# A change to a kernel

A Trainium2 kernel in Tile for eight cores. Each change is traced through the code before it is run; then its result is given, and at the end why.

## The inputs

From the reference program:

~~~python
D_MODEL = 1024
BATCH = 1
SEQ = 1024
DEPTH = 2
GRID_W = 64
N_HEADS = 16
N_KV_HEADS = 4
HEAD_DIM = D_MODEL // N_HEADS
GROUP = N_HEADS // N_KV_HEADS
Q_BLOCK = 128
ROPE_THETA = 10000.0
ATTN_QKV = N_HEADS * HEAD_DIM + 2 * N_KV_HEADS * HEAD_DIM
GLA_HEADS = 4
GLA_DK = D_MODEL // 2 // GLA_HEADS
GLA_DV = D_MODEL // GLA_HEADS
GLA_QK = GLA_HEADS * GLA_DK
GLA_V = GLA_HEADS * GLA_DV
GATE_RANK = 16
GATE_TAU = 16.0
GLA_CHUNK = 64
GLA_IN = 2 * GLA_QK + 2 * GLA_V + 2 * GATE_RANK
D_FF = 4 * D_MODEL
N_MIXERS = 2
N_ATTN = (DEPTH + 1) // 2
N_GLA = DEPTH // 2
EPS = 1e-6
kernel_name = 'hybrid_gqa_axialrope_bigla_sqrelu'
_drawn_inputs = setup_float32
def setup_float32(seed: int = 0) -> dict:
    key = jax.random.key(0)
    ks = jax.random.split(key, 16)
    nrm = lambda k, shape, fan_in: jax.random.normal(k, shape, jnp.float32) * (fan_in ** -0.5)
    gain = lambda k, shape: 1.0 + 0.05 * jax.random.normal(k, shape, jnp.float32)
    return {
        'x': jax.random.normal(ks[0], (BATCH, SEQ, D_MODEL), jnp.float32),
        'norm_mix': gain(ks[1], (DEPTH, D_MODEL)),
        'norm_mlp': gain(ks[2], (DEPTH, D_MODEL)),
        'attn_w_qkv': nrm(ks[3], (N_ATTN, D_MODEL, ATTN_QKV), D_MODEL),
        'attn_q_norm': gain(ks[4], (N_ATTN, HEAD_DIM)),
        'attn_k_norm': gain(ks[5], (N_ATTN, HEAD_DIM)),
        'attn_w_o': nrm(ks[6], (N_ATTN, N_HEADS * HEAD_DIM, D_MODEL), N_HEADS * HEAD_DIM),
        'gla_w_in': nrm(ks[7], (N_GLA, D_MODEL, GLA_IN), D_MODEL),
        'gla_w_gate_up': nrm(ks[8], (N_GLA, 2, GATE_RANK, GLA_QK), GATE_RANK),
        'gla_b_gate': 0.1 * jax.random.normal(ks[9], (N_GLA, 2, GLA_QK), jnp.float32),
        'gla_out_norm': gain(ks[10], (N_GLA, GLA_DV)),
        'gla_w_o': nrm(ks[11], (N_GLA, GLA_V, D_MODEL), GLA_V),
        'mlp_w_in': nrm(ks[12], (DEPTH, D_MODEL, D_FF), D_MODEL),
        'mlp_w_out': nrm(ks[13], (DEPTH, D_FF, D_MODEL), D_FF),
        'final_norm': gain(ks[14], (D_MODEL,)),
    }
def setup_float32(seed=0):
    import zlib
    import numpy as np
    out = dict(_drawn_inputs(seed))
    spreads = {}
    factors = {'attn_q_norm': 8.0, 'attn_k_norm': 8.0, 'gla_b_gate': 3.001, 'gla_out_norm': 2.938}
    for name, (base, spread) in spreads.items():
        noise = np.random.default_rng([zlib.crc32(name.encode()), seed]).standard_normal(out[name].shape)
        drawn = base * np.exp(spread * noise) if base else spread * noise
        out[name] = __import__('jax').numpy.asarray(drawn.astype(out[name].dtype))
    for name, factor in factors.items():
        out[name] = (out[name] * factor).astype(out[name].dtype)
    return out
def setup_inputs():
    return {k: jnp.asarray(v).astype(jnp.bfloat16) for k, v in setup_float32(0).items()}
~~~

## The kernel

This version passes the check below. Parts that the changes do not touch are left out, as marked.

~~~python
import numpy as np
import ml_dtypes
from concourse import mybir, bass
from concourse.libnrt import PhysicalAddress, get_dma_mask_from_physical, logical_to_physical_core_id
AF = mybir.ActivationFunctionType
OP = mybir.AluOpType
AX = mybir.AxisListType
ET = mybir.EngineType
F32 = mybir.dt.float32
BF = mybir.dt.bfloat16
F16 = mybir.dt.float16
GROUPS = [list(range(8))]
EPS = 1e-6
NBF = ml_dtypes.bfloat16
def input_shard_spec():
    return {"x": (None, ("core_a", "core_b", "hbm"), None)}
def _peers(arm):
    me = arm.logical % 8
    base = arm.logical - me
    out = []
    for r in range(8):
        ph = logical_to_physical_core_id(base + r, arm.node_id_4, trn_type="TRN2")
        out.append((r, PhysicalAddress.from_phys(ph), get_dma_mask_from_physical(arm.pa.phys, ph)))
    return me, out
def _tables():
    t = {}
    eye = np.eye(128, dtype=np.float32)
    perm = np.zeros((128, 128), np.float32)
    sgn = np.zeros(128, np.float32)
    for d in range(128):
        e = d + 16 if (d % 32) < 16 else d - 16
        perm[e, d] = 1.0
        sgn[d] = -1.0 if (d % 32) < 16 else 1.0
    blk = np.zeros((128, 128), np.float32)
    blk[:64, :64] = 1 / 64
# ... lines 36 to 40 left out
    for c in range(8):
        pos = c * 128 + np.arange(128)
        p = np.where(isrow[:, None], (pos // 64)[None, :], (pos % 64)[None, :]).astype(np.float32)
        ang = (p * inv[d % 16][:, None]).astype(np.float32)
        rope[c, :, :128] = np.cos(ang)
        rope[c, :, 128:] = np.sin(ang) * sgn[:, None]
    t["rope"] = rope.reshape(1024, 256)
    e64 = np.zeros((128, 128), np.float32)
# ... lines 49 to 51 left out
    t["c16"] = np.concatenate([eye, perm, e64, e0, eye * (-1 / 64)], axis=1).astype(np.float16)
    j = np.arange(128)[:, None]
    c = np.arange(128)[None, :]
    same = (j // 64) == (c // 64)
    s = 1 / 16
# ... lines 57 to 70 left out
    m = np.zeros((8, 8, 8, 2), np.float32)
    for me in range(8):
        for src in range(8):
            for jj in range(8):
                if src < jj < me:
                    m[me, src, jj, 0] = 1
                if me < jj < src:
                    m[me, src, jj, 1] = 1
    own = np.where(np.eye(8) > 0, -1e4, 0.0).astype(np.float32)
    m = np.concatenate([m.reshape(8, 128), own], axis=1)
    t["segm"] = np.repeat(m.reshape(8, 1, 136), 128, axis=1).reshape(1024, 136).astype(np.float32)
    return t
def kernel(tc, ins, outs):
    nc = tc.nc
    V, S, T, G = nc.vector, nc.scalar, nc.tensor, nc.gpsimd
# ... lines 86 to 91 left out
    wp = tc.alloc_tile_pool(name="wp", bufs=12)
    cp = tc.alloc_tile_pool(name="cp", bufs=1)
    pp = tc.alloc_tile_pool(name="pp", bufs=1, space=bass.MemoryType.PSUM)
    ppa = tc.alloc_tile_pool(name="ppa", bufs=1, space=bass.MemoryType.PSUM)
    def psA(dt=F32, shape=(128, 1024)):
        return ppa.tile(list(shape), dt, tag="A", name="psA", bufs=2)
    def psB(dt=F32, shape=(128, 512)):
        return pp.tile(list(shape), dt, tag="B", name="psB", bufs=4)
    def ct(shape, dt, name, bufs=1):
        return cp.tile(list(shape), dt, name=name, tag=name, bufs=bufs)
    wdma = []
    gates = {}
    DEPTH = 2
    def after(i, j):
        tc.add_manual_dep(i, j.name, mybir.DependencyInfo(mybir.DependencyClass.Sync, mybir.DependencyReason.DATA),
                          reason="order")
    def behind(i, j):
        tc.add_manual_dep(i, j.name, mybir.DependencyInfo(mybir.DependencyClass.NoSync, mybir.DependencyReason.DATA),
                          reason="order")
    def load_w(src):
        t = wp.tile([128, 4096], BF, tag="w", name="w")
        a, n = src.shape[1], src.shape[2]
        v = t[:, : a * n].rearrange("p (a n) -> p a n", a=a)
        i = nc.sync.dma_start(out=v, in_=src).ins
        if len(wdma) >= DEPTH:
            after(i, wdma[-DEPTH])
        if len(wdma) in gates:
            after(i, gates.pop(len(wdma)))
        wdma.append(i)
        return v
    def bc(ap, n):
        return ap.unsqueeze(1).to_broadcast([128, n, ap.shape[-1]])
    ap_ = tc.alloc_tile_pool(name="ap", bufs=1)
    def at(shape, dt, name, bufs=1):
        return ap_.tile(list(shape), dt, name=name, tag=name, bufs=bufs)
    xin = ct([128, 1024], BF, "xin")
# ... lines 128 to 148 left out
    ident = cbf[:, 0:128]
    blk64 = cbf[:, 128:256]
    onesm = cbf[:, 256:384]
# ... lines 152 to 158 left out
    V.memset(epsT[:], EPS)
    def rsqrt(dst, src, tmp, scale=1.0):
        S.activation(tmp, src, AF.Ln, bias=epsT[0:src.shape[0]], scale=scale)
        S.activation(dst, tmp, AF.Exp, scale=-0.5)
    def norm_bc(sq, ps, name):
        for k in range(8):
            T.matmul(ps[:, 0:128], lhsT=onesm, rhs=sq[:, k, :], start=(k == 0), stop=(k == 7))
        tmp = ct([128, 128], F32, "rtmp")
        r = ct([128, 128], F32, name)
        rsqrt(r[:], ps[:, 0:128], tmp[:])
        return r
# ... lines 170 to 174 left out
    V.tensor_scalar(xr[:], xin[:], ss[:, 2:3], None, OP.mult)
    def scaled(hg, src, g):
        for k in range(8):
            G.tensor_scalar(hg[:, k, :], src[:, k, :], g[:, k:k + 1], 0.0, OP.mult, OP.add)
    def outp(acc, w2, src, k0, k1):
        if k1 < 8:
            order = [(d, k) for k in range(k0, k1) for d in range(8)]
        else:
            order = [(d, k) for d in range(8) for k in range(k0, k1)]
        for d, k in order:
            T.matmul(acc[d // 4][:, d % 4, :], lhsT=w2[d // 4][:, k, (d % 4) * 128:(d % 4 + 1) * 128], rhs=src[:, k, :],
                     start=(k == 0 and d % 4 == 0), stop=(k == 7 and d % 4 == 3))
    def residual(acc, hprev, hg, g, hname):
        xg = ct([128, 8, 128], BF, "xg")
        for k in range(8):
            V.scalar_tensor_tensor(xg[:, k, :], acc[k // 4][:, k % 4, :], g[:, k:k + 1], hg[:, k, :], OP.mult, OP.add)
        h = ct([128, 8, 128], F32, hname)
        sq = ct([128, 8, 128], BF, "sq")
        for i in range(2):
            V.tensor_add(h[:, i * 4:i * 4 + 4, :], acc[i][:], hprev[:, i * 4:i * 4 + 4, :])
            S.activation(sq[:, i * 4:i * 4 + 4, :], h[:, i * 4:i * 4 + 4, :], AF.Square)
        return xg, h, sq
# ... lines 197 to 210 left out
    kvall = at([128, 8, 516], F16, "kvall")
    def gain_cols(dst, src, n):
        gps = psB()
        T.matmul(gps[:, 0:n], lhsT=src, rhs=ident[0:n, 0:n], start=True, stop=True)
        V.tensor_copy(dst, gps[:, 0:n])
    warm = at([128, 512], BF, "warm")
    V.memset(warm[:], 1.0)
    def warmup(n):
        wps = psA()
        for i in range(n):
            T.matmul(wps[:, 0:512], lhsT=warm[:, 0:128], rhs=warm[:], start=True, stop=True)
    ENG = {ET.PE, ET.DVE, ET.Activation, ET.Pool}
# ... lines 223 to 230 left out
    def kzero(g):
        lo = 64 if g % 2 == 0 else 0
        G.memset(kaug[g][lo:lo + 64, :], 0.0)
        G.memset(kaug[g][lo:lo + 1, :], 64.0)
# ... lines 235 to 244 left out
    def gains():
        gain_cols(gq[:], qkn[:, :], 2)
        V.tensor_copy(gTb[:], gq[:])
        gpp = psB()
        T.matmul(gpp[:, 0:2], lhsT=perm16, rhs=gTb[:], start=True, stop=True)
        V.tensor_copy(gp2[:], gpp[:, 0:2])
    def gain_tabs(i):
        V.tensor_scalar(rt[:, i, 0, :], rope[:, 0:128], gq[:, i:i + 1], None, OP.mult)
        V.tensor_scalar(rt[:, i, 1, :], rope[:, 128:256], gp2[:, i:i + 1], None, OP.mult)
    def x_transp():
        for k in (0, 2, 4, 6):
            tp = psB(BF, (128, 2, 128))
            for kk in range(2):
                T.transpose(tp[:, kk, :], xin[:, (k + kk) * 128:(k + kk + 1) * 128], ident)
            S.copy(xT[:, k:k + 2, :], tp[:])
    v3 = lambda a: a.rearrange("p (n t) -> p n t", t=128)
    def rope_a(P, n):
        w = n * 128
        sq = at([128, 512], BF, "rsq", 2)
        qc = at([128, 512], F16, "rqc", 2)
        S.activation(sq[:, :w], P, AF.Square)
        (S.copy if n == 4 else V.tensor_copy)(qc[:, :w], P)
        return sq, qc
    def rope_mm(sq, qc, n, wide=False):
        w = n * 128
        if wide:
            both = psA()
            ms, mp = both[:, 0:512], both[:, 512:1024]
        else:
            ms, mp = psB(), psB()
        T.matmul(ms[:, 0:w], lhsT=blk64, rhs=sq[:, :w], start=True, stop=True)
        T.matmul(mp[:, 0:w], lhsT=perm16, rhs=qc[:, :w], start=True, stop=True)
        return ms, mp
    def rope_b(ms, n):
        w = n * 128
        tmp = at([128, 512], F32, "rtm", 2)
        rr = at([128, 512], F32, "rrr", 2)
        rsqrt(rr[:, :w], ms[:, 0:w], tmp[:, :w])
        return rr
    def rope_t1(qc, n, which):
        w = n * 128
        t1 = at([128, 512], F32, "rt1", 2)
        (G if n == 4 else V).tensor_mul(v3(t1[:, :w]), v3(qc[:, :w]), bc(rt[:, which, 0, :], n))
        return t1
    def rope_t2(mp, n, which):
        w = n * 128
        t2 = at([128, 512], F32, "rt2", 2)
        V.tensor_mul(v3(t2[:, :w]), v3(mp[:, 0:w]), bc(rt[:, which, 1, :], n))
        return t2
    def kmm(j):
        for k in range(8):
            T.matmul(kps[:, j, :], lhsT=w_k_[:, k, j * 128:(j + 1) * 128], rhs=xnT[:, k, :],
                     start=(k == 0), stop=(k == 7))
    def vmm(k0, k1):
        for k in range(k0, k1):
            T.matmul(vps_[:], lhsT=xnT[:, k, :], rhs=w_v_[:, k, :], start=(k == 0), stop=(k == 7))
# ... lines 301 to 318 left out
    def q_w(t, k, eng):
        o, i = (w_qp[t][:, k, :].rearrange("p (i u d) -> p u i d", i=4, u=2),
                w_q[t][:, k, :].rearrange("p (u i d) -> p u i d", u=2, i=4))
        (S.copy if eng is S else eng.tensor_copy)(o, i)
    gain_tabs(0)
    with tc.collective(replica_groups=GROUPS, shared_outs=[kvall[:]], sems=1) as cc:
# ... lines 325 to 328 left out
        gates[len(wdma)] = mk
        w_q[1] = load_w(wqkv[:, :, 512:1024])
        for g in (2, 3):
            kzero(g)
        cc.wait_inc(cc.sems[0], inc, acquire=[kvall[:]])
    qsq = [None] * 2
    qmm = [None] * 2
# ... lines 336 to 339 left out
    def q_a(t, i0, i1):
        if i0 == 0:
            qp[t] = psB()
        for i in range(i0, i1):
            for k in range(8):
                T.matmul(qp[t][:, i * 128:(i + 1) * 128], lhsT=w_qp[t][:, k, i * 128:(i + 1) * 128], rhs=xnT[:, k, :],
                         start=(k == 0), stop=(k == 7))
        if i1 == 4:
            qsq[t] = rope_a(qp[t][:], 4)
    def q_b(t):
        qmm[t] = rope_mm(*qsq[t], 4, t == 1)
        qrr[t] = rope_b(qmm[t][0], 4)
        qt1[t] = rope_t1(qsq[t][1], 4, 0)
    def q_t2(t):
        qt2[t] = rope_t2(qmm[t][1], 4, 0)
    def q_add(t):
        V.tensor_add(qt1[t][:], qt1[t][:], qt2[t][:])
    def q_out(g):
        t = g // 2
        p0 = 64 * (g % 2)
        V.tensor_mul(qa[g][p0:p0 + 64].rearrange("p i t -> p (i t)"), qt1[t][p0:p0 + 64, :], qrr[t][p0:p0 + 64, :])
    def kall(g, r0, r1):
        j = g // 2
        return kvall[:, r0:r1, j * 128:(j + 1) * 128]
    def kcopy(g):
        lo = 0 if g % 2 == 0 else 64
        G.tensor_copy(kaug[g][lo:lo + 64, :].rearrange("p (r t) -> p r t", r=8), kall(g, 0, 8)[lo:lo + 64])
# ... lines 367 to 376 left out
    def warm_s():
        wps = psB()
        T.matmul(wps[:, 0:256], lhsT=warm[:, 0:128], rhs=warm[:, 0:256], start=True, stop=True)
    ot = at([128, 1024], F16, "ot")
    w_o = [load_w(ins["attn_w_o"][0].rearrange("(k p) n -> p k n", p=128)[:, :, t * 512:(t + 1) * 512]) for t in range(2)]
    def s1(g, i):
        ro = 64 if g % 2 == 0 else 0
        ps = psA()
        for hf in range(2):
            T.matmul(ps[:, hf * 512:(hf + 1) * 512], lhsT=qa[g][:, i, :], rhs=kall(g, hf * 4, hf * 4 + 4),
                     start=True, stop=True)
        V.reduce_max(mz[g % 2][:, i, ro:ro + 1], ps[:], axis=AX.X)
    def mrow(g):
        ro = 64 if g % 2 == 0 else 0
        mr = psB()
        for ii in range(4):
            T.matmul(mr[:, ii * 128:(ii + 1) * 128], lhsT=mz[g % 2][:, ii, :], rhs=identn,
                     start=True, stop=True)
        S.copy(qa[g][ro:ro + 1].rearrange("p i t -> p (i t)"), mr[ro:ro + 1, 0:512])
    pvt = {}
    def s2(g, r):
        ps = psB()
        T.matmul(ps[:], lhsT=kaug[g][:, r * 128:(r + 1) * 128], rhs=qa[g][:].rearrange("p i t -> p (i t)"),
                 start=True, stop=True)
        pt = at([128, 4, 128], F16, "pt", 4)
        S.activation(pt[:].rearrange("p a c -> p (a c)"), ps[:], AF.Exp, scale=0.125)
        return pt
    def pvm(g, r, pt):
        if r == 0:
            pvt[g] = psB(F32, (128, 4, 65))
        pv = pvt[g]
        va = kvall[:, r, 256 + g * 65:256 + (g + 1) * 65]
        for i in range(4):
            T.matmul(pv[:, i, :], lhsT=pt[:, i, :], rhs=va, start=(r == 0 and i == 0), stop=(r == 7 and i == 3))
        if r == 7:
            rec = at([128, 4], F32, "rec", 2)
            V.reciprocal(rec[:], pv[:, :, 64])
            V.tensor_mul(ot[:, g * 256:(g + 1) * 256].rearrange("p (i d) -> p i d", i=4), pv[:, :, 0:64],
                         rec[:].unsqueeze(2).to_broadcast([128, 4, 64]))
    sT = ct([128, 8, 128], F16, "sT")
    def transp(dst, src, k, idn, dt):
        tp = psB(dt, (128, 2, 128))
        for kk in range(2):
            T.transpose(tp[:, kk, :], src[:, (k + kk) * 128:(k + kk + 1) * 128], idn)
        S.copy(dst[:, k:k + 2, :], tp[:])
    def later():
        kcopy(2)
        kcopy(3)
        scaled(hgx, xT, gmlp[0])
    side = {1: [warm_s], 2: [lambda: q_a(1, 0, 2)], 3: [lambda: q_out(1), lambda: q_a(1, 2, 4), lambda: mrow(0)],
            4: [lambda: q_b(1), lambda: q_t2(1), later], 5: [lambda: q_add(1), lambda: q_out(2)], 6: [lambda: q_out(3)]}
    before = {}
    ppc_ = []
    def psC(dt=F32, shape=(128, 512)):
        return ppc_[0].tile(list(shape), dt, tag="C", name="psC", bufs=4)
    if True:
        lead = 5
        for n in range(lead):
            s1(n // 4, n % 4)
            for f in side.get(n, ()):
                f()
        pend = []
        opl = [(d, k) for k in range(6) for d in range(8)]
        def op1(d, k):
            T.matmul(acc[d // 4][:, d % 4, :], lhsT=w_o[d // 4][:, k, (d % 4) * 128:(d % 4 + 1) * 128],
                     rhs=sT[:, k, :], start=(k == 0 and d % 4 == 0), stop=False)
        for n in range(16):
            g, i = n // 4, n % 4
# ... lines 445 to 451 left out
            if m == 16:
                ppa.release()
                ppc_.append(tc.alloc_tile_pool(name="ppc", bufs=1, space=bass.MemoryType.PSUM, reuse_waits="tile"))
                acc = [psC(F32, (128, 4, 128)) for _ in range(2)]
            if i == 3 and g < 3:
                mrow(g + 1)
            for r in (2 * i, 2 * i + 1):
                pend.append((g, r, s2(g, r)))
                if len(pend) > 2:
                    pvm(*pend.pop(0))
                if g == 3:
                    for _ in range(6):
                        op1(*opl.pop(0))
            if i == 1 and g >= 1:
                transp(sT, ot, 2 * (g - 1), ident16, F16)
        while pend:
            pvm(*pend.pop(0))
        ppc = ppc_[0]
        transp(sT, ot, 6, ident16, F16)
        outp(acc, w_o, sT, 6, 8)
    front.__exit__(None, None, None)
    x1, h1, sq1 = residual(acc, xT, hgx, gmlp[0], "h1")
    ap_.release()
    def mlp(layer, xg, h, sq, last):
        win = ins["mlp_w_in"][layer].rearrange("(k p) n -> p k n", p=128)
        wout = ins["mlp_w_out"][layer].rearrange("(k p) n -> p k n", p=128)
        st = {}
        pend = []
        def outb(b, wo, hh):
            acc = st["acc"]
            def one(j, d, last_mm):
                if last:
                    T.matmul(acc[d][:], lhsT=hh[:, j, :], rhs=wo[:, j, d * 512:(d + 1) * 512],
                             start=False, stop=last_mm)
                else:
                    T.matmul(acc[d // 4][:, d % 4, :], lhsT=wo[:, j, d * 128:(d + 1) * 128], rhs=hh[:, j, :],
                             start=(b == 0 and j == 0 and d % 4 == 0), stop=last_mm)
            nd = 2 if last else 8
            if b < 7:
                for j in range(4):
                    for d in range(nd):
                        one(j, d, False)
            else:
                for d in range(nd):
                    for j in range(4):
                        one(j, d, j == 3 and (last or d % 4 == 3))
        def evac(b, wo, hp):
            t = ct([128, 4, 128], BF, "mt", 2)
            V.scalar_tensor_tensor(t[:], hp[:], 0.0, bc(st["r"][:], 4), OP.max, OP.mult)
            hh = ct([128, 4, 128], BF, "mh", 3)
            S.activation(hh[:], t[:], AF.Square)
            pend.append((b, wo, hh))
        late = []
        for b in range(8):
            wi = load_w(win[:, :, b * 512:(b + 1) * 512])
            wo = load_w(wout[:, b * 4:(b + 1) * 4, :])
            hp = psB(F32, (128, 4, 128))
            if b == 0:
                for k in range(8):
                    for j in range(4):
                        T.matmul(hp[:, j, :], lhsT=wi[:, k, j * 128:(j + 1) * 128], rhs=xg[:, k, :],
                                 start=(k == 0 and j == 0), stop=(k == 7 and j == 3))
            else:
                for j in range(4):
                    for k in range(8):
                        T.matmul(hp[:, j, :], lhsT=wi[:, k, j * 128:(j + 1) * 128], rhs=xg[:, k, :],
                                 start=(k == 0), stop=(k == 7))
            if b == 0:
                late.append((b, wo, hp))
                continue
            if b == 1:
                st["r"] = norm_bc(sq, psB(), "rm")
                evac(*late.pop())
                if last:
                    hb = ct([128, 8, 128], BF, "xin")
                    G.tensor_copy(hb[:], h[:])
                evac(b, wo, hp)
                continue
            evac(b, wo, hp)
            if b == 2:
                st["acc"] = [psC(F32, (128, 4, 128)) if not last else psC() for _ in range(2)]
                if last:
                    for k in range(8):
                        T.matmul(st["acc"][k // 4][:, (k % 4) * 128:(k % 4 + 1) * 128], lhsT=hb[:, k, :], rhs=ident,
                                 start=(k % 4 == 0), stop=False)
                outb(*pend.pop(0))
            outb(*pend.pop(0))
        outb(*pend.pop(0))
        return st["acc"]
    PE_ORDER = tc.manual_schedule(engines={mybir.EngineType.PE})
    hg1 = ct([128, 8, 128], F32, "hg1")
    scaled(hg1, h1, gmix[1])
    with PE_ORDER:
        acc = mlp(0, x1, h1, sq1, False)
    gp = tc.alloc_tile_pool(name="gp", bufs=1)
    def gt(shape, dt, name, bufs=1):
        return gp.tile(list(shape), dt, name=name, tag=name, bufs=bufs)
    gw = ins["gla_w_in"][0].rearrange("(k p) n -> p k n", p=128)
    def late_load(out, in_):
        after(nc.sync.dma_start(out=out, in_=in_).ins, wdma[-4])
    late_load(cbf[:, 384:1152], tabs["cbf"][:, 384:1152])
    wz = gt([128, 8, 64], BF, "wz")
    G.memset(wz[:], 0.0)
    for i in range(2):
        late_load(wz[:, :, i * 32:i * 32 + 16], gw[:, :, 3072 + i * 16:3088 + i * 16])
    wg = gt([64, 512], BF, "wg")
    for i in range(2):
        late_load(wg[i * 32:i * 32 + 16, :], ins["gla_w_gate_up"][0, i])
        late_load(wg[i * 32 + 16:i * 32 + 17, :], ins["gla_b_gate"][0, i:i + 1, :])
    mask = gt([128, 2, 128], BF, "mask")
    late_load(mask[:].rearrange("p a b -> p (a b)"), tabs["mask"][:, :])
    segt = gt([128, 136], F32, "segt")
    segm = segt[:, 0:128].rearrange("p (a b) -> p a b", a=8)
    late_load(segt[:], tabs["segm"][bass.ds(pid_sp * 128, 128), :])
    gout = gt([128, 256], BF, "gout")
    late_load(gout[:], ins["gla_out_norm"][0:1, :].to_broadcast([128, 256]))
    gfin = gt([128, 1024], BF, "gfin")
    late_load(gfin[:], ins["final_norm"][:].unsqueeze(0).to_broadcast([128, 1024]))
    zT = gt([64, 128], F16, "zT")
    G.memset(zT[:], 1.0)
    def proj_tok(ps, w, k0=0, k1=8):
        for k in range(k0, k1):
            T.matmul(ps, lhsT=x2[:, k, :], rhs=w[:, k, :], start=(k == 0), stop=(k == 7))
    def mm_t(w, ps, h0, h1):
        for h in range(h0, h1):
            for k in range(8):
                T.matmul(ps[:, h, :], lhsT=w[:, k, h * 128:(h + 1) * 128], rhs=x2[:, k, :],
                         start=(k == 0), stop=(k == 7))
    w_k = load_w(gw[:, :, 512:1024])
    w_v = [load_w(gw[:, :, 1024 + t * 512:1536 + t * 512]) for t in range(2)]
    w_r = [load_w(gw[:, :, 2048 + t * 512:2560 + t * 512]) for t in range(2)]
    w_qg = load_w(gw[:, :, 0:512])
    w_go = [load_w(ins["gla_w_o"][0].rearrange("(k p) n -> p k n", p=128)[:, :, t * 512:(t + 1) * 512]) for t in range(2)]
    dE = gt([128, 2, 4, 256], F32, "dE")
    dN = gt([128, 2, 4, 128], F32, "dN")
    kE = gt([128, 2, 512], F32, "kE")
    ltot = gt([128, 2, 4], F32, "ltot")
    kseg = gt([128, 2, 512], BF, "kseg")
    lg = gt([128, 2, 512], BF, "lg")
    vb = gt([128, 1024], BF, "vb")
    st = gt([128, 2, 1024], BF, "st")
    kr = gt([128, 4, 128], F32, "kr")
    qr = gt([128, 4, 128], F32, "qr")
    hg2 = ct([128, 8, 128], F32, "hg")
    rtk = gt([128, 1], F32, "rtk")
    rtkt = gt([128, 1], F32, "rtkt")
    lall = gt([128, 8, 8], F32, "lall")
    def ring(name):
        return wp.tile([128, 4096], BF, tag="w", name=name)
    st8 = [ring("st8")[:].rearrange("p (r f) -> p r f", r=8) for _ in range(2)]
    land = [ring("land")[:].rearrange("p (r f) -> p r f", r=8) for _ in range(2)]
    with tc.manual_schedule(engines={ET.PE, ET.DVE, ET.Activation, ET.Pool}):
        x2, h2, sq2 = residual(acc, h1, hg1, gmix[1], "h2")
        scaled(hg2, h2, gmlp[1])
        zp = psB()
        kp = psB()
        for k in range(8):
            T.matmul(zp[0:64, 0:128], lhsT=wz[:, k, :], rhs=x2[:, k, :], start=(k == 0), stop=(k == 7))
            proj_tok(kp[:], w_k, k, k + 1)
        r2 = norm_bc(sq2, psC(), "r2")
        rps = psC()
        for k in range(8):
            T.matmul(rps[:, 0:1], lhsT=sq2[:, k, :], rhs=onesm[:, 0:1], start=(k == 0), stop=(k == 7))
        rsqrt(rtk[:], rps[:, 0:1], rtkt[:])
        for i in range(2):
            V.tensor_mul(zT[i * 32:i * 32 + 16, :], zp[i * 32:i * 32 + 16, 0:128], r2[i * 32:i * 32 + 16, :])
        vps = [psB() for _ in range(2)]
        proj_tok(vps[0][:], w_v[0])
        V.tensor_scalar(vb[:, 0:512], vps[0][:], rtk[:], None, OP.mult)
        lps = [psC() for _ in range(2)]
        for i in range(2):
            T.matmul(lps[i][:], lhsT=zT[i * 32:i * 32 + 17, :], rhs=wg[i * 32:i * 32 + 17, :], start=True, stop=True)
        for i in range(2):
            la = gt([128, 512], F32, "la", 2)
            S.activation(la[:], lps[i][:], AF.Abs)
            S.activation(la[:], la[:], AF.Exp, scale=-1.0)
            S.activation(la[:], la[:], AF.Ln, bias=1.0)
            V.scalar_tensor_tensor(lg[:, i, :], lps[i][:], 0.0, la[:], OP.min, OP.subtract)
        proj_tok(vps[1][:], w_v[1])
        V.tensor_scalar(vb[:, 512:1024], vps[1][:], rtk[:], None, OP.mult)
        qps = psB(F32, (128, 4, 128))
        tot = psC()
        for i in range(2):
            mm_t(w_qg, qps, 2 * i, 2 * i + 2)
            kep = psC()
            T.matmul(kep[:], lhsT=tsm[i], rhs=lg[:, i, :], start=True, stop=True)
            S.activation(kE[:, i, :], kep[:], AF.Exp)
            V.scalar_tensor_tensor(kseg[:, i, :], kp[:], rtk[:], kE[:, i, :], OP.mult, OP.mult)
            c0 = 255 if i == 0 else 192
            for h in range(4):
                T.matmul(tot[:, i * 4 + h:i * 4 + h + 1], lhsT=lg[:, i, h * 128:(h + 1) * 128],
                         rhs=tmat[i][:, c0:c0 + 1], start=(i == 0 and h == 0), stop=(i == 1 and h == 3))
        V.scalar_tensor_tensor(qr[:], qps[:], 128 ** -0.5, bc(r2[:], 4), OP.mult, OP.mult)
        V.tensor_copy(ltot[:].rearrange("p a b -> p (a b)"), tot[:, 0:8])
        with tc.collective(replica_groups=GROUPS, shared_outs=[lall[:]], sems=1) as cc:
            inc = cc.remote_dma_broadcast_einops(lall[:], ltot[:].rearrange("p a b -> p (a b)"), remote_sem=cc.sems[0],
                                                 repeat="R p f -> S p R f")
            cc.wait_inc(cc.sems[0], inc, acquire=[lall[:]])
        bps = {}
        def bdecay(i):
            for hp in range(2):
                bp = psC(F32, (128, 2, 256))
                for h in range(2):
                    hh = hp * 2 + h
                    T.matmul(bp[:, h, :], lhsT=lg[:, i, hh * 128:(hh + 1) * 128], rhs=tmat[i],
                             start=(h == 0), stop=(h == 1))
                bps[i, hp] = bp
        def bexp(i):
            for hp in range(2):
                S.activation(dE[:, i, hp * 2:hp * 2 + 2], bps[i, hp][:], AF.Exp)
                S.activation(dN[:, i, hp * 2:hp * 2 + 2], bps[i, hp][:, :, 0:128], AF.Exp, scale=-1.0)
        bdecay(0)
        for hp in range(2):
            for i in range(2):
                sp_ = psB(F32, (128, 2, 256))
                for h in range(2):
                    hh = hp * 2 + h
                    T.matmul(sp_[:, h, :], lhsT=kseg[:, i, hh * 128:(hh + 1) * 128], rhs=vb[:, hh * 256:(hh + 1) * 256],
                             start=(h == 0), stop=(h == 1))
                f = sp_[:].rearrange("p h v -> p (h v)")
                (V.tensor_copy if i == 0 else S.copy)(st[:, i, hp * 512:(hp + 1) * 512], f)
            for r in range(8):
                eng, pid = (S, pid_s) if r == 7 else (G, pid_g) if r >= 4 else (V, pid_v)
                d = nc.s_assert_within((pid + (8 - r)) >> 3, 0, 1)
                (eng.copy if eng is S else eng.tensor_copy)(st8[hp][:, r, :], st[:, bass.ds(d, 1), hp * 512:(hp + 1) * 512].rearrange("p a f -> p (a f)"))
            with tc.collective(replica_groups=GROUPS, shared_outs=[land[hp]], sems=1) as cc:
                inc = cc.remote_dma_broadcast_einops(land[hp], st8[hp], remote_sem=cc.sems[0], rearrange="R P S F -> S P R F")
                cc.wait_inc(cc.sems[0], inc, acquire=[land[hp]])
                gates[len(wdma) + 2] = cc.last_trigger.ins
            if hp == 0:
                bexp(0)
                bdecay(1)
        bexp(1)
        kps = psC(F32, (128, 4, 128))
        mm_t(w_k, kps, 0, 4)
        rpp = [psC() for _ in range(2)]
        for t in range(2):
            proj_tok(rpp[t][:], w_r[t])
        AB = [(0, 64), (64, 128)]
# ... lines 691 to 694 left out
        for i in range(2):
            (a0, a1), (b0, b1) = AB if i == 0 else AB[::-1]
            q4 = qs[:, (1 - i) * 4:(2 - i) * 4, :]
            V.tensor_mul(qe[:, i], qr[:], dE[:, i, :, 0:128])
            V.tensor_mul(q4[:, :, b0:b1], qr[:, :, b0:b1], dE[:, i, :, 192:256])
            S.copy(q4[:, :, a0:a1], qe[:, i, :, a0:a1])
        wx = gt([128, 8, 4, 16], F32, "wx")
        l16 = lall[:].rearrange("p r (d h) -> p h (r d)", h=4)
        G.tensor_mul(wx[:], segm.unsqueeze(2).to_broadcast([128, 8, 4, 16]),
                     l16.unsqueeze(1).to_broadcast([128, 8, 4, 16]))
        ws = gt([128, 8, 4], F32, "ws")
        V.tensor_reduce(ws[:], wx[:], axis=AX.X, op=OP.add)
        V.tensor_add(ws[:], ws[:], segt[:, 128:136].unsqueeze(2).to_broadcast([128, 8, 4]))
        wse = gt([128, 8, 4], F32, "wse")
        S.activation(wse[:], ws[:], AF.Exp)
        V.scalar_tensor_tensor(kr[:], kps[:], 1.0, bc(r2[:], 4), OP.mult, OP.mult)
        am = [gt([128, 4, 128], BF, "am%d" % i) for i in range(2)]
        ips = [psB(F32, (128, 4, 128)) for _ in range(2)]
        def intra_k(i):
            (a0, a1), (b0, b1) = AB if i == 0 else AB[::-1]
            V.tensor_mul(ke[:, i], kr[:], dN[:, i])
            V.tensor_mul(kx[:, i, :, a0:a1], kr[:, :, a0:a1], dE[:, i, :, 128:192])
            G.tensor_copy(kx[:, i, :, b0:b1], ke[:, i, :, b0:b1])
        def intra_mm(i):
            ps = ips[i]
            (a0, a1), (b0, b1) = AB if i == 0 else AB[::-1]
            for h in range(4):
                T.matmul(ps[:, h, a0:a1], lhsT=ke[:, i, h, :], rhs=qe[:, i, h, a0:a1], start=(h == 0), stop=False)
                T.matmul(ps[:, h, b0:b1], lhsT=kx[:, i, h, :], rhs=qe[:, i, h, b0:b1], start=False, stop=(h == 3))
        qx = [gt([128, 4, 128], BF, "qx%d" % s) for s in range(8)]
        def qsel(s):
            eng, pid = (G, pid_g) if s in (4, 6) else (S, pid_s) if s in (5, 7) else (V, pid_v)
            off = nc.s_assert_within((pid + (7 - s)) >> 3, 0, 1) * 4
            if eng is S:
                for h in range(4):
                    S.activation(qx[s][:, h, :], qs[:, bass.ds(off + h, 1), :].rearrange("p a t -> p (a t)"), AF.Copy,
                                 scale=wse[:, s, h:h + 1])
            else:
                eng.tensor_mul(qx[s][:], qs[:, bass.ds(off, 4), :], wse[:, s, :].unsqueeze(2).to_broadcast([128, 4, 128]))
        intra_k(0)
        intra_mm(0)
        for s in (0, 4, 1, 5, 2, 6, 3, 7):
            qsel(s)
        ops = [psB(F32, (128, 2, 256)) for _ in range(2)]
        for hp in range(2):
            for h in range(2):
                hh = hp * 2 + h
                for s in (0, 1, 4, 5, 2, 3, 6, 7):
                    T.matmul(ops[hp][:, h, :], lhsT=qx[s][:, hh, :], rhs=land[hp][:, s, h * 256:(h + 1) * 256],
                             start=(s == 0 and h == 0), stop=False)
        intra_k(1)
        intra_mm(1)
        for i in range(2):
            V.tensor_mul(am[i][:], ips[i][:], bc(mask[:, i, :], 4))
        og = gt([128, 4, 256], BF, "og")
        sil = gt([128, 1024], BF, "sil")
        for t in range(2):
            S.activation(sil[:, t * 512:(t + 1) * 512], rpp[t][:], AF.Silu, scale=rtk[:])
        S.preload_act_table_set("natural_log_exp_and_others")
        G.tensor_mul(og[:], sil[:].rearrange("p (h v) -> p h v", h=4), bc(gout[:], 4))
        oss = gt([128, 4], F32, "oss")
        orr = gt([128, 4], F32, "orr")
        ort = gt([128, 4], F32, "ort")
        ob = gt([128, 1024], BF, "ob")
        sTb = ct([128, 8, 128], BF, "sT")
        def fin_heads(hp):
            op = ops[hp]
            for h in range(2):
                hh = hp * 2 + h
                for i in range(2):
                    T.matmul(op[:, h, :], lhsT=am[i][:, hh, :], rhs=vb[:, hh * 256:(hh + 1) * 256],
                             start=False, stop=(i == 1 and h == 1))
            for h in range(2):
                hh = hp * 2 + h
                osq = gt([128, 256], BF, "osq", 2)
                S.activation(osq[:], op[:, h, :], AF.Square, accum_out=oss[:, hh:hh + 1])
            c = slice(hp * 2, hp * 2 + 2)
            rsqrt(orr[:, c], oss[:, c], ort[:, c], scale=1.0 / 256)
            for h in range(2):
                hh = hp * 2 + h
                V.scalar_tensor_tensor(ob[:, hh * 256:(hh + 1) * 256], op[:, h, :], orr[:, hh:hh + 1], og[:, hh, :],
                                       OP.mult, OP.mult)
        fin_heads(0)
        fin_heads(1)
        acc = [psC(F32, (128, 4, 128)) for _ in range(2)]
        for k in (0, 2):
            transp(sTb, ob, k, ident, BF)
        outp(acc, w_go, sTb, 0, 4)
        for k in (4, 6):
            transp(sTb, ob, k, ident, BF)
        outp(acc, w_go, sTb, 4, 8)
    x3, h3, sq3 = residual(acc, h2, hg2, gmlp[1], "h1")
    with tc.manual_schedule(engines={mybir.EngineType.PE}):
        fin = mlp(1, x3, h3, sq3, True)
    fss = gt([128, 2], F32, "fss")
    for t in range(2):
        fsq = gt([128, 512], BF, "fsq", 2)
        S.activation(fsq[:], fin[t][:], AF.Square, accum_out=fss[:, t:t + 1])
    fs1 = gt([128, 1], F32, "fs1")
    V.tensor_add(fs1[:], fss[:, 0:1], fss[:, 1:2])
    frt = gt([128, 1], F32, "frt")
    fr = gt([128, 1], F32, "fr")
    rsqrt(fr[:], fs1[:], frt[:], scale=1.0 / 1024)
    fo = gt([128, 1024], BF, "fo")
    for t in range(2):
        V.scalar_tensor_tensor(fo[:, t * 512:(t + 1) * 512], fin[t][:], fr[:], gfin[:, t * 512:(t + 1) * 512], OP.mult, OP.mult)
    fin8 = [ring("fin8")[:].rearrange("p (r f) -> p r f", r=4) for _ in range(2)]
    with tc.collective(replica_groups=GROUPS, shared_outs=fin8, sems=7) as cc:
        for arm in tc.SwitchCoreId([mybir.EngineType.Pool]):
            me, ps = _peers(arm)
            r, pa, msk = ps[0]
            if me:
                cc.remote_dma(fin8[me // 4][:, me % 4, :], fo[:], remote_sem=cc.sems[me - 1],
                              pid=pa.pnc, routing_id=pa.rid, dma_engine_mask=msk)
            else:
                cc.wait_entry_barrier(synchronizes=fin8)
                for r in range(1, 8):
                    cc.wait_inc(cc.sems[r - 1], 16 if r < 4 else 8, acquire=[fin8[r // 4][:, r % 4, :]])
    with tc.If(pid_sp == 0):
        nc.sync.dma_start(out=out[0, 0:128, :], in_=fo[:])
        for r in range(1, 8):
            nc.sync.dma_start(out=out[0, r * 128:(r + 1) * 128, :], in_=fin8[r // 4][:, r % 4, :])
    gp.release()
    ppc.release()
    pp.release()
    cp.release()
    wp.release()
~~~

## The check

Each version is built for the chip and then run in the instruction-level simulator with its race detector on. The run must end, and the outputs must be finite and agree with the reference within bounds. A version can fail by a data race, a semaphore race, a deadlock, NaN or inf, wrong values, a read of memory that it has not written, or a refusal by the build. The simulator fills memory that was never written with NaN and refuses most reads of bytes that still belong to an earlier tile. Tile gives a tile its slot at its first write; tiles of one tag take their slots in the order in which the code first writes them, while other ready work may be reordered; a deadlock over slots is found when the kernel is built.

## Change 1, to the kernel above

~~~diff
--- before.py
+++ after.py
@@ -13,7 +13,8 @@
 EPS = 1e-6
 NBF = ml_dtypes.bfloat16
 def input_shard_spec():
-    return {"x": (None, ("core_a", "core_b", "hbm"), None)}
+    return {"x": (None, ("core_a", "core_b", "hbm"), None), "mlp_w_in": (None, None, "hbm"),
+            "mlp_w_out": (None, "hbm", None)}
 def _peers(arm):
     me = arm.logical % 8
     base = arm.logical - me
@@ -472,80 +473,120 @@
     front.__exit__(None, None, None)
     x1, h1, sq1 = residual(acc, xT, hgx, gmlp[0], "h1")
     ap_.release()
+    def pair_send(dst, src):
+        with tc.collective(replica_groups=GROUPS, shared_outs=[dst], sems=1) as cc:
+            for arm in tc.SwitchCoreId([ET.Pool]):
+                me, ps = _peers(arm)
+                r, pa, msk = ps[me ^ 1]
+                trig = cc.remote_dma(dst, src, remote_sem=cc.sems[0], pid=pa.pnc, routing_id=pa.rid,
+                                     dma_engine_mask=msk)
+            cc.wait_inc(cc.sems[0], 16, acquire=[dst])
+        return trig
+    mq = tc.alloc_tile_pool(name="mq", bufs=1)
+    def mt_(shape, dt, name, bufs=1):
+        return mq.tile(list(shape), dt, name=name, tag=name, bufs=bufs)
     def mlp(layer, xg, h, sq, last):
         win = ins["mlp_w_in"][layer].rearrange("(k p) n -> p k n", p=128)
         wout = ins["mlp_w_out"][layer].rearrange("(k p) n -> p k n", p=128)
-        st = {}
-        pend = []
-        def outb(b, wo, hh):
-            acc = st["acc"]
-            def one(j, d, last_mm):
+        wi = [load_w(win[:, :, b * 512:(b + 1) * 512]) for b in range(4)]
+        wo = [load_w(wout[:, b * 4:(b + 1) * 4, :]) for b in range(4)]
+        xp = mt_([128, 8, 128], BF, "xp")
+        rcv = mt_([128, 1024], BF, "rcv")
+        snd = mt_([128, 1024], BF, "snd")
+        rcs = mt_([128, 1024], BF, "rcs")
+        pair_send(xp[:], xg[:])
+        def inproj(b, x, kouter=False):
+            hp = psB(F32, (128, 4, 128))
+            for n in range(32):
+                j, k = (n % 4, n // 4) if kouter else (n // 8, n % 8)
+                T.matmul(hp[:, j, :], lhsT=wi[b][:, k, j * 128:(j + 1) * 128], rhs=x[:, k, :],
+                         start=(n == 0) if kouter else (k == 0), stop=(k == 7 and (j == 3 or not kouter)))
+            return hp
+        def outb(acc, b, hh, first, fin):
+            def one(j, d):
                 if last:
-                    T.matmul(acc[d][:], lhsT=hh[:, j, :], rhs=wo[:, j, d * 512:(d + 1) * 512],
-                             start=False, stop=last_mm)
+                    T.matmul(acc[d][:], lhsT=hh[:, j, :], rhs=wo[b][:, j, d * 512:(d + 1) * 512],
+                             start=(first and b == 0 and j == 0), stop=(fin and b == 3 and j == 3))
                 else:
-                    T.matmul(acc[d // 4][:, d % 4, :], lhsT=wo[:, j, d * 128:(d + 1) * 128], rhs=hh[:, j, :],
-                             start=(b == 0 and j == 0 and d % 4 == 0), stop=last_mm)
+                    T.matmul(acc[d // 4][:, d % 4, :], lhsT=wo[b][:, j, d * 128:(d + 1) * 128], rhs=hh[:, j, :],
+                             start=(first and b == 0 and j == 0 and d % 4 == 0),
+                             stop=(fin and b == 3 and j == 3 and d % 4 == 3))
             nd = 2 if last else 8
-            if b < 7:
+            if b < 3:
                 for j in range(4):
                     for d in range(nd):
-                        one(j, d, False)
+                        one(j, d)
             else:
                 for d in range(nd):
                     for j in range(4):
-                        one(j, d, j == 3 and (last or d % 4 == 3))
-        def evac(b, wo, hp):
-            t = ct([128, 4, 128], BF, "mt", 2)
-            V.scalar_tensor_tensor(t[:], hp[:], 0.0, bc(st["r"][:], 4), OP.max, OP.mult)
-            hh = ct([128, 4, 128], BF, "mh", 3)
+                        one(j, d)
+        def evac(b, hp):
+            t = mt_([128, 4, 128], BF, "mt", 2)
+            V.scalar_tensor_tensor(t[:], hp[:], 0.0, bc(r[:], 4), OP.max, OP.mult)
+            hh = mt_([128, 4, 128], BF, "mo", 4)
             S.activation(hh[:], t[:], AF.Square)
-            pend.append((b, wo, hh))
-        late = []
-        for b in range(8):
-            wi = load_w(win[:, :, b * 512:(b + 1) * 512])
-            wo = load_w(wout[:, b * 4:(b + 1) * 4, :])
-            hp = psB(F32, (128, 4, 128))
-            if b == 0:
-                for k in range(8):
-                    for j in range(4):
-                        T.matmul(hp[:, j, :], lhsT=wi[:, k, j * 128:(j + 1) * 128], rhs=xg[:, k, :],
-                                 start=(k == 0 and j == 0), stop=(k == 7 and j == 3))
-            else:
-                for j in range(4):
-                    for k in range(8):
-                        T.matmul(hp[:, j, :], lhsT=wi[:, k, j * 128:(j + 1) * 128], rhs=xg[:, k, :],
-                                 start=(k == 0), stop=(k == 7))
-            if b == 0:
-                late.append((b, wo, hp))
-                continue
-            if b == 1:
-                st["r"] = norm_bc(sq, psB(), "rm")
-                evac(*late.pop())
-                if last:
-                    hb = ct([128, 8, 128], BF, "xin")
-                    G.tensor_copy(hb[:], h[:])
-                evac(b, wo, hp)
-                continue
-            evac(b, wo, hp)
-            if b == 2:
-                st["acc"] = [psC(F32, (128, 4, 128)) if not last else psC() for _ in range(2)]
-                if last:
-                    for k in range(8):
-                        T.matmul(st["acc"][k // 4][:, (k % 4) * 128:(k % 4 + 1) * 128], lhsT=hb[:, k, :], rhs=ident,
-                                 start=(k % 4 == 0), stop=False)
-                outb(*pend.pop(0))
-            outb(*pend.pop(0))
-        outb(*pend.pop(0))
-        return st["acc"]
+            return hh
+        def evac_p(hp):
+            t = mt_([128, 4, 128], BF, "mt", 2)
+            S.activation(t[:], hp[:], AF.Relu)
+            hh = mt_([128, 4, 128], BF, "mp", 3)
+            V.tensor_mul(hh[:], t[:], t[:])
+            return hh
+        own = [inproj(0, xg, True), inproj(1, xg)]
+        nps = psB()
+        r = norm_bc(sq, nps, "rm")
+        if last:
+            for k in range(8):
+                T.matmul(nps[:, 128:129], lhsT=sq[:, k, :], rhs=onesm[:, 0:1], start=(k == 0), stop=(k == 7))
+            rc = mt_([128, 2], F32, "rc")
+            rsqrt(rc[:, 0:1], nps[:, 128:129], rc[:, 1:2])
+            r2 = mt_([128, 1], F32, "rc2")
+            V.tensor_mul(r2[:], rc[:, 0:1], rc[:, 0:1])
+            hb = ct([128, 8, 128], BF, "xin")
+            G.tensor_copy(hb[:], h[:])
+        else:
+            r2 = mt_([128, 128], F32, "r2m")
+            V.tensor_mul(r2[:], r[:], r[:])
+        own = [evac(b, own[b]) for b in range(2)]
+        own += [evac(b, inproj(b, xg)) for b in (2, 3)]
+        shape = (128, 512) if last else (128, 4, 128)
+        accp = [psC(F32, shape) for _ in range(2)]
+        hps = [evac_p(inproj(0, xp)), evac_p(inproj(1, xp))]
+        outb(accp, 0, hps[0], True, True)
+        hps.append(evac_p(inproj(2, xp)))
+        outb(accp, 1, hps[1], True, True)
+        hps.append(evac_p(inproj(3, xp)))
+        outb(accp, 2, hps[2], True, True)
+        outb(accp, 3, hps[3], True, True)
+        fl = (lambda a: a) if last else (lambda a: a.rearrange("p a b -> p (a b)"))
+        S.copy(snd[:, 0:512], fl(accp[0][:]))
+        V.tensor_copy(snd[:, 512:1024], fl(accp[1][:]))
+        gates[len(wdma) + 4] = pair_send(rcv[:], snd[:]).ins
+        acc = [psC(F32, shape) for _ in range(2)]
+        if last:
+            for k in range(8):
+                T.matmul(acc[k // 4][:, (k % 4) * 128:(k % 4 + 1) * 128], lhsT=hb[:, k, :], rhs=ident,
+                         start=(k % 4 == 0), stop=False)
+        for b in range(4):
+            outb(acc, b, own[b], not last, False)
+        if last:
+            V.tensor_scalar(rcs[:], rcv[:], r2[:], None, OP.mult)
+        else:
+            v3_ = lambda a: a.rearrange("p (n t) -> p n t", t=128)
+            V.tensor_mul(v3_(rcs[:]), v3_(rcv[:]), bc(r2[:], 8))
+        for d in range(2):
+            T.matmul(fl(acc[d][:]), lhsT=ident, rhs=rcs[:, d * 512:(d + 1) * 512], start=False, stop=True)
+        return acc
     PE_ORDER = tc.manual_schedule(engines={mybir.EngineType.PE})
     hg1 = ct([128, 8, 128], F32, "hg1")
     scaled(hg1, h1, gmix[1])
     with PE_ORDER:
         acc = mlp(0, x1, h1, sq1, False)
     gp = tc.alloc_tile_pool(name="gp", bufs=1)
-    def gt(shape, dt, name, bufs=1):
-        return gp.tile(list(shape), dt, name=name, tag=name, bufs=bufs)
+    def gt(shape, dt, name, bufs=1, tag=None):
+        return gp.tile(list(shape), dt, name=name, tag=tag or name, bufs=bufs)
+    def g2k(shape, dt, name):
+        return gt(shape, dt, name, 4, "t2k")
     gw = ins["gla_w_in"][0].rearrange("(k p) n -> p k n", p=128)
     def late_load(out, in_):
         after(nc.sync.dma_start(out=out, in_=in_).ins, wdma[-4])
@@ -584,7 +625,6 @@
     w_go = [load_w(ins["gla_w_o"][0].rearrange("(k p) n -> p k n", p=128)[:, :, t * 512:(t + 1) * 512]) for t in range(2)]
     dE = gt([128, 2, 4, 256], F32, "dE")
     dN = gt([128, 2, 4, 128], F32, "dN")
-    kE = gt([128, 2, 512], F32, "kE")
     ltot = gt([128, 2, 4], F32, "ltot")
     kseg = gt([128, 2, 512], BF, "kseg")
     lg = gt([128, 2, 512], BF, "lg")
@@ -622,7 +662,7 @@
         for i in range(2):
             T.matmul(lps[i][:], lhsT=zT[i * 32:i * 32 + 17, :], rhs=wg[i * 32:i * 32 + 17, :], start=True, stop=True)
         for i in range(2):
-            la = gt([128, 512], F32, "la", 2)
+            la = g2k([128, 512], F32, "la")
             S.activation(la[:], lps[i][:], AF.Abs)
             S.activation(la[:], la[:], AF.Exp, scale=-1.0)
             S.activation(la[:], la[:], AF.Ln, bias=1.0)
@@ -635,8 +675,9 @@
             mm_t(w_qg, qps, 2 * i, 2 * i + 2)
             kep = psC()
             T.matmul(kep[:], lhsT=tsm[i], rhs=lg[:, i, :], start=True, stop=True)
-            S.activation(kE[:, i, :], kep[:], AF.Exp)
-            V.scalar_tensor_tensor(kseg[:, i, :], kp[:], rtk[:], kE[:, i, :], OP.mult, OP.mult)
+            kE = g2k([128, 512], F32, "kE")
+            S.activation(kE[:], kep[:], AF.Exp)
+            V.scalar_tensor_tensor(kseg[:, i, :], kp[:], rtk[:], kE[:], OP.mult, OP.mult)
             c0 = 255 if i == 0 else 192
             for h in range(4):
                 T.matmul(tot[:, i * 4 + h:i * 4 + h + 1], lhsT=lg[:, i, h * 128:(h + 1) * 128],
@@ -746,8 +787,8 @@
         intra_mm(1)
         for i in range(2):
             V.tensor_mul(am[i][:], ips[i][:], bc(mask[:, i, :], 4))
-        og = gt([128, 4, 256], BF, "og")
-        sil = gt([128, 1024], BF, "sil")
+        og = g2k([128, 4, 256], BF, "og")
+        sil = g2k([128, 1024], BF, "sil")
         for t in range(2):
             S.activation(sil[:, t * 512:(t + 1) * 512], rpp[t][:], AF.Silu, scale=rtk[:])
         S.preload_act_table_set("natural_log_exp_and_others")
@@ -755,7 +796,7 @@
         oss = gt([128, 4], F32, "oss")
         orr = gt([128, 4], F32, "orr")
         ort = gt([128, 4], F32, "ort")
-        ob = gt([128, 1024], BF, "ob")
+        ob = g2k([128, 1024], BF, "ob")
         sTb = ct([128, 8, 128], BF, "sT")
         def fin_heads(hp):
             op = ops[hp]
@@ -788,14 +829,14 @@
         fin = mlp(1, x3, h3, sq3, True)
     fss = gt([128, 2], F32, "fss")
     for t in range(2):
-        fsq = gt([128, 512], BF, "fsq", 2)
+        fsq = gt([128, 512], BF, "fsq", 1)
         S.activation(fsq[:], fin[t][:], AF.Square, accum_out=fss[:, t:t + 1])
     fs1 = gt([128, 1], F32, "fs1")
     V.tensor_add(fs1[:], fss[:, 0:1], fss[:, 1:2])
     frt = gt([128, 1], F32, "frt")
     fr = gt([128, 1], F32, "fr")
     rsqrt(fr[:], fs1[:], frt[:], scale=1.0 / 1024)
-    fo = gt([128, 1024], BF, "fo")
+    fo = g2k([128, 1024], BF, "fo")
     for t in range(2):
         V.scalar_tensor_tensor(fo[:, t * 512:(t + 1) * 512], fin[t][:], fr[:], gfin[:, t * 512:(t + 1) * 512], OP.mult, OP.mult)
     fin8 = [ring("fin8")[:].rearrange("p (r f) -> p r f", r=4) for _ in range(2)]
@@ -815,6 +856,7 @@
         for r in range(1, 8):
             nc.sync.dma_start(out=out[0, r * 128:(r + 1) * 128, :], in_=fin8[r // 4][:, r % 4, :])
     gp.release()
+    mq.release()
     ppc.release()
     pp.release()
     cp.release()
~~~

### Trace

1. Inventory, in diff order.
 - `input_shard_spec`: `mlp_w_in` is split on axis 2 and `mlp_w_out` on axis 1, over "hbm".
 - `pair_send`: one collective, one semaphore, a remote DMA to core `me ^ 1`, a wait for 16.
 - Pool `mq`: tags xp, rcv, snd, rcs, mt(2), mo(4), mp(3), rc, rc2, r2m.
 - `mlp`: 8 loads instead of 16; own and peer tokens; PSUM tags B and C; a new `gates` entry.
 - `gt` gains `tag`; `g2k` shares tag t2k, 4 slots, among la, kE, og, sil, ob, fo; kE is split per direction; fsq drops to 1 buffer; `mq.release()` is added.

2. Shard shapes. Is each load inside its input? x is cut over three axes into 8 pieces of 128 rows, so hbm is taken as a factor of 2. D_FF 4096 becomes 2048 per core. `win[:, :, b * 512:(b + 1) * 512]` ends at 2048 for b=3. `wout` has 2048/128 = 16 blocks, and `b * 4:(b + 1) * 4` ends at 16. With hbm last in x's axis tuple it is the lowest bit of the row index, so `me ^ 1` holds the other half.

3. Algebra. Own tokens: `max(hp,0)*r`, squared, times half of W_out. Peer tokens: `AF.Relu` then `V.tensor_mul(hh[:], t[:], t[:])`, without r. The receiver multiplies by r². Layer 0 has features on partitions and tokens on columns, so `bc(r2[:], 8)` over `[128, 8, 128]` scales each token. The last layer has tokens on partitions; `r2` is `[128, 1]`, from `lhsT=sq[:, k, :], rhs=onesm[:, 0:1]`. `fl` puts d=0..3 in snd columns 0:512 and d=4..7 in 512:1024, the order in which the final identity matmuls read them. The two halves add once each.

4. Semaphore count. Does 16 suit each pair? The closing collective waits `16 if r < 4 else 8` on sends to core 0. Pair 0/1 is among the 16s, and the other pairs have the same neighbour relation and take their own `msk`. The Trainium skill's DMA page says only the full increment means that the data landed; each collective has one sender per receiver, so no other DMA fills this count.

5. May the peer write `xp` or `rcv` too early? `shared_outs=[dst]` names the buffer. The final collective calls `wait_entry_barrier` only on core 0, which sends nothing, and its seven senders call `cc.remote_dma` alone. In `pair_send` every core sends, so each takes the sender path. `cc.wait_inc(..., acquire=[dst])` stands before the first matmul on xp and before the multiply on rcv. The second layer's xp and rcv are new tiles in the same slots, acquired after the first tiles' readers.

6. Cross-core wait cycle? Each core sends xg before its peer inproj and sends snd before the final identity matmuls. PE order is inproj 0 and 1 own, norm, inproj 2 and 3 own, peer work, accp, own outb, identity matmuls. accp needs the peer's xg only, and rcs needs the peer's accp, which precedes the peer's own wait. No cycle.

7. PSUM B, 4 slots. Own 0 and own 1 take slots 0 and 1, nps 2, own 2 slot 3. Own 3 needs a slot back: that of nps, free after its last read, or that of own 0, released by `evac(0, ...)`, which needs r from nps; the PE has already issued nps. Peer tiles then follow their evacuations. PSUM C: accp 2 plus acc 2 = 4. Earlier acc tiles end in `residual`. Closed.

8. Accumulation flags. kouter: only n=0 starts; n=1..3 find clear bits and overwrite. Otherwise j groups run one after another, each with k=0 start and k=7 stop. nps: the second group's start clears bits of the finished first group, not its data (the skill's PSUM page); Tile's same-bank tracking orders the PE write against the Scalar read. accp in layer 0 starts at b=0, j=0, d%4=0 and stops at b=3, j=3, d%4=3; both banks close before `S.copy` and `V.tensor_copy`. acc in the last layer is opened by hb, k=0 and k=4, then `first=not last` is False; the identity matmul over 512 columns closes each bank.

9. mq slots. mp has 3 for four hps: hps[3] needs hps[0] back, read by `outb(accp, 0, ...)`, which PE runs before inproj(3, xp). mo has 4 for four own tiles. mt alternates 2, each read by the next operation. hb reuses tag xin, `[128, 8, 128]` BF, 2048 bytes, as before. `own = [evac(b, own[b]) ...]` reads the old list. No cycle.

10. Ring of 12. mlp(0) holds 8. The GLA part then loads 8, plus st8 2 and land 2 = 12, all mlp(0) slots being free by then. mlp(1) holds 8, fin8 takes 2. The gate key `len(wdma) + 4` falls on the fifth GLA load, w_r[1]; its trigger depends on mlp(0) loads, not on GLA loads. In mlp(1) the new key meets no later load. The earlier key `len(wdma) + 2` now falls on wi[2], whose land trigger is older. One doubt remains: `trig` is the instruction of the last switch arm, so the dependency names an instruction inside a switch; how the builder resolves that is not shown.

11. t2k, first writes: la, la, kE, kE, sil, og, ob, fo. All are 2048 bytes (512 F32 or 1024 BF). sil takes la0, read last by the `lg` subtraction; og takes la1; ob and fo take the kE slots after `kseg`. Every release comes from an instruction before the reuser, in the manual order too. og is written after sil although its `tile()` call is first, which matches slot order by first write.

12. SBUF. mq: 4·2048 + 2·1024 + 4·1024 + 3·1024 + 512 = 17920 plus rc and rc2. cp loses mt and mh, 5120. gp: minus 4096 (kE), 4096 (la), 6144 (og, sil, ob), 2048 (fo), 1024 (fsq), plus 8192, is minus 9216. Net about +3.6 KiB. Part of cp is left out, so the total cannot be formed; it remains an open risk of a refusal. Release order gp, mq is the reverse of allocation.

13. Operands. Pool touches no PSUM: G only copies h to hb. Relu reads PSUM on Scalar; `tensor_mul` for r2m and rc2 reads SBUF with matching partitions. Matmul operands are bf16 in SBUF. The bf16 rounding of snd and rcs is of the size of the roundings already present. xg, sent by DMA, is next overwritten in residual 2, which comes after acc.

14. Weighing. No certain fault was found. The riskiest new access is the peer's remote write into rcv and its read by the rcs multiply, closed by `cc.wait_inc(cc.sems[0], 16, acquire=[dst])` with the sender's entry handling. The gate on a switch-arm instruction and the unformed space total keep some doubt. The forecast is that the version passes.

Verdict before the run: it passes the check (chance of passing: 72 in 100).

### Result

The version failed with a semaphore race.

~~~text
concourse.bass_interp.WorkerRaceCondition: Worker process crashed during simulation: 2 (exit code 1), 3 (exit code 1), 4 (exit code 1), 8 (exit code 1)
Worker 2 raised bass_rust.SemaphoreRace: core 4 (I-1899) increments semaphore 255:monotonic_255 from 32 to 34 and is ordered neither after Pool (I-948)'s wait for it >= 32 nor after core 1 (I-940) (incremented it to 18), core 7 (I-940) (incremented it to 20), core 3 (I-940) (incremented it to 22), core 5 (I-940) (incremented it to 24), core 4 (I-940) (incremented it to 26), core 6 (I-940) (incremented it to 28), core 2 (I-940) (incremented it to 30), core 0 (I-940) (incremented it to 32), which that wait counted: on hardware it may land first and be what that wait saw instead.
(The other workers' errors are in this exception's `raised`, and on stderr.)
~~~

## Trying a fix

Every `pair_send` opens a collective over `GROUPS`, all eight cores. The message fits its entry signals: eight increments of 2 (I-940) carry semaphore 255 from 16 to 32, Pool's I-948 waits for 32, and core 4's I-1899, likely the next collective's signal, makes it 34. Step 5 looked only at the pair. Core 4 gets data from core 5 alone, so nothing tells it that an unrelated core has passed I-948, or that the eight signals have landed there; its own wait concerns its own semaphore. The broadcasts of the old kernel gave this proof, since each receiver counted all eight senders. The line at fault is the lone `cc.remote_dma(dst, src, ...)`. One repair is to let every core hear from all eight in each pair collective before the next signal. Mending `pair_send` covers all four calls and the collectives after them.

~~~diff
--- before.py
+++ after.py
@@ -475,5 +475,7 @@
     ap_.release()
     def pair_send(dst, src):
-        with tc.collective(replica_groups=GROUPS, shared_outs=[dst], sems=1) as cc:
+        with tc.collective(replica_groups=GROUPS, shared_outs=[dst, tok8[:]], sems=2) as cc:
+            inc = cc.remote_dma_broadcast_einops(tok8[:], tok[:], remote_sem=cc.sems[1],
+                                                 repeat="R p f -> S p R f")
             for arm in tc.SwitchCoreId([ET.Pool]):
                 me, ps = _peers(arm)
@@ -482,8 +484,12 @@
                                      dma_engine_mask=msk)
             cc.wait_inc(cc.sems[0], 16, acquire=[dst])
+            cc.wait_inc(cc.sems[1], inc, acquire=[tok8[:]], block_collective=True)
         return trig
     mq = tc.alloc_tile_pool(name="mq", bufs=1)
     def mt_(shape, dt, name, bufs=1):
         return mq.tile(list(shape), dt, name=name, tag=name, bufs=bufs)
+    tok = mt_([128, 8], F32, "tok")
+    tok8 = mt_([128, 8, 8], F32, "tok8")
+    V.memset(tok[:], 0.0)
     def mlp(layer, xg, h, sq, last):
         win = ins["mlp_w_in"][layer].rearrange("(k p) n -> p k n", p=128)
~~~

Each core sends the token after its entry wait, and Pool waits for all eight tokens, so a following signal comes after every core's wait. The shared `tok8` also ties consecutive pair collectives together. The cost is 288 bytes per partition and one more semaphore. Risks are a broadcast mixed with switch arms in one collective, the order of the signal for `lall` behind the Pool wait, the space total, and a fault hidden until now, such as the count of 16 per pair. Chance of passing: 56 in 100.

The patched version passed the check.

The run confirms that the patched version passes the check; it was not run on a chip. For the check the patch cures the fault, and it keeps both pair exchanges. The token broadcast, the shared `tok8` and `block_collective=True` were not tested apart, so none is proven needed alone; the Pool wait may add more order than needed. Given up are 288 bytes per partition, a second semaphore, and overlap of later Pool work with the exchange. "Mending `pair_send` covers all four calls and the collectives after them" rests on the pass. Why the old broadcasts passed is the try's inference.

## Why change 1 failed

The rule is the detector's: a later increment is safe when it is ordered after the wait, or after the increments which that wait counted. By default `cc.wait_inc` holds no engine, and here a pair's count covers only the partner's wait. Before the change the collectives ahead of the last one that are printed whole are broadcasts to all eight cores; `kcopy`, a Pool read of `kvall`, likely gave the order after the first one, whose sends stand in left-out lines.

A core goes on only after its own wait has counted all eight announcements, so an early pass elsewhere finds every core already ready (inferred, not run). The early pass then does no harm by itself.

On a chip. Only the checker objects to this; by the code and the pages no harm to the result on a chip follows (not run).

The trace in hindsight. No step visited the barrier between one collective and the next. Step 4 asked about a semaphore count, but only about `cc.sems[0]`: "each collective has one sender per receiver, so no other DMA fills this count". The entry barrier, with eight signallers, was not counted.

Step 5 came nearest. It cited `wait_entry_barrier` and answered with "each takes the sender path", which leaves unasked whether one collective's barrier is settled on all cores before the next one signals.

Step 6 looked only for a wait cycle and did not ask how far one core may run ahead of the six cores outside its pair. Step 14 then took the data wait, with the sender's entry handling, as what closes the riskiest access, and forecast a pass. Its doubt about the gate on a switch-arm instruction was not the fault: the patched version keeps that gate. The byte sums of step 12 recount: 17920 - 5120 - 9216 = 3584, plus the few bytes of rc and rc2.

To carry over. When a change puts pairwise exchanges inside collectives over a larger group, check what orders each core's next entry-barrier signal on the same semaphore after every other core's previous wait on it, or after the increments which that wait counted; a partner's data by itself need not cover the other cores.
